# A change to a kernel

A Trainium2 kernel in raw Bass. Each change is traced through the code before it is run; then its result is given, and at the end why.

## The inputs

From the reference program:

~~~python
D_MODEL = 1024
BATCH = 1
SEQ = 512
DEPTH = 2
N_MIXERS = 2
EPS = 1e-6
NEG_INF = -1e30
FORCE_SCORE = 1e9
N_HEADS = 16
HEAD_DIM = 64
N_KV_GROUPS = 4
HEADS_PER_GROUP = N_HEADS // N_KV_GROUPS
ATTN_WIDTH = N_HEADS * HEAD_DIM
KV_WIDTH = N_KV_GROUPS * HEAD_DIM
CMP_BLOCK = 32
CMP_STRIDE = 16
CMP_HIDDEN = 256
SEL_BLOCK = 64
SEL_TOPK = 16
WINDOW = 512
Q_BLOCK = 64
NSA_IN = ATTN_WIDTH + 6 * KV_WIDTH + 3 * N_HEADS + ATTN_WIDTH
SSM_WIDTH = D_MODEL
SSM_GROUP = 16
SSM_GROUPS = SSM_WIDTH // SSM_GROUP
SSM_STATE = 64
SCAN_CHUNK = 128
DT_MIN = 1e-3
DT_MAX = 1e-1
SB_HEADS = 8
SB_HEAD_DIM = 64
SB_WIDTH = SB_HEADS * SB_HEAD_DIM
RET_HEADS = 4
RET_HEAD_DIM = 128
RET_WIDTH = RET_HEADS * RET_HEAD_DIM
EVEN_IN = 3 * SB_WIDTH + 4 * RET_WIDTH
GLA_HEADS = 4
GLA_DK = 128
GLA_DV = 256
GLA_K_WIDTH = GLA_HEADS * GLA_DK
GLA_V_WIDTH = GLA_HEADS * GLA_DV
GLA_GATE_RANK = 16
GLA_GATE_TAU = 16.0
ODD_IN = 2 * GLA_K_WIDTH + 2 * GLA_V_WIDTH + GLA_GATE_RANK
D_FF = 2816
def setup_inputs(seed=0):
    out = dict(first_inputs(seed))
    for name, value in second_inputs(seed + 1).items():
        if name != "x":
            out[name + "_2"] = value
    return out
def setup_inputs(seed=0):
    import zlib
    import numpy as np
    out = dict(_drawn_inputs(seed))
    spreads = {}
    factors = {'l0_norm': 4.307,
     'l0_cmp_k_pe': 8.0,
     'l0_cmp_v_pe': 8.0,
     'l1_norm': 5.506,
     'l1_lambda_re': 34.076,
     'l1_b_re': 2.893,
     'l1_b_im': 2.874,
     'l1_c_re': 2.891,
     'l1_c_im': 2.887,
     'sb_q_gain_2': 8.0,
     'sb_k_gain_2': 8.0,
     'ret_out_gain_2': 4.869,
     'gla_b_alpha_2': 3.188,
     'gla_out_gain_2': 20.199,
     'ffn_conv_b_2': 7.995,
     'ffn_norm_g_2': 3.989}
    for name, (base, spread) in spreads.items():
        noise = np.random.default_rng([zlib.crc32(name.encode()), seed]).standard_normal(out[name].shape)
        drawn = base * np.exp(spread * noise) if base else spread * noise
        out[name] = __import__('jax').numpy.asarray(drawn.astype(out[name].dtype))
    for name, factor in factors.items():
        out[name] = (out[name] * factor).astype(out[name].dtype)
    return out
~~~

## The kernel

This version passes the check below. Parts that the changes do not touch are left out, as marked.

~~~python
from contextlib import ExitStack
import numpy as np
import concourse.bass as bass
from concourse import mybir
F32 = mybir.dt.float32
F32R = mybir.dt.float32r
ALU = mybir.AluOpType
ACT = mybir.ActivationFunctionType
AX = mybir.AxisListType
ds = bass.ds
P = 128
S = 512
D = 1024
KC = D // P
EPS = 1e-6
DFF = 2816
FT = DFF // P
RING = 4
SLAB = KC * P
N_NSA, N_S5, N_FINAL, N_MIX0, N_FFN0, N_MIX1, N_FFN1 = range(7)
NORMS = 7
LOG_EXP = "natural_log_exp_and_others"
STAGES = [("nsa_kv", 8, 1), ("cmp", 8, 2), ("nsa_rest", 20, 1), ("nsa_out", 8, 1),
          ("s5_in", 16, 1), ("s5_glu", 16, 1), ("s5_out", 8, 1),
          ("even_in", 28, 1), ("even_out", 8, 1), ("up0", 2 * FT, 1), ("down0", 24, 3),
          ("odd_in", 24, 1), ("odd_out", 8, 1), ("up1", 2 * FT, 1), ("down1", 24, 3)]
def plan(names):
    t0, o0, n, t, o = {}, {}, {}, 0, 0
    for name, tiles, per_output in STAGES:
        if name not in names:
            continue
        t0[name], o0[name], n[name] = t, o, tiles
        t, o = t + tiles, o + tiles // per_output
    return t0, o0, n, t
def build(nc, A, out, names=tuple(s[0] for s in STAGES)):
    T0, O0, NT, TILES = plan(names)
    norms = [n for n, stage in enumerate(("nsa_kv", "s5_in", "s5_in", "even_in", "up0", "odd_in", "up1"))
             if stage in names]
    ORDER = {key: n for n, key in enumerate(norms)}
    with ExitStack() as ctx:
        def sb(name, shape, dt=F32):
            return ctx.enter_context(nc.sbuf_tensor(name, shape, dt))
        def sem(name):
            return ctx.enter_context(nc.semaphore(name))
        psum = ctx.enter_context(nc.psum_tensor("bank", [P, 8, S], F32))
# ... lines 46 to 51 stand in the diff
        raw = sb("raw", [P, RING, SLAB])
        whi = sb("whi", [P, 2, SLAB], F32R)
        wlo = sb("wlo", [P, 2, SLAB], F32R)
        tables = sb("tables", [P, A["tables"].shape[1]])
        gains = sb("gains", [P, NORMS, KC])
        sq = sb("sq", [P, 2, S])
# ... lines 58 to 67 stand in the diff
        eps2c = tables[:, 2 * P + 1:2 * P + 2]
        in_group = tables[:, 2 * P + 8:2 * P + 40]
        base = (nc.sbuf_base + 63) // 64 * 64
        used = [base]
        def at(name, shape, dt=F32, offset=None):
            size = int(np.prod(shape[1:])) * 4
            offset = used[0] if offset is None else offset
            used[0] = offset + (size + 63) // 64 * 64
            assert used[0] <= nc.sbuf_usable_end, (name, used[0])
            return nc.alloc_sbuf_tensor_at(name, shape, dt, offset=offset)
        w_landed = [sem(f"w_landed{s}") for s in range(RING)]
        w_hi = sem("w_hi")
        w_lo = sem("w_lo")
        tile_done = sem("tile_done")
        acc_free = [sem("acc_free0"), sem("acc_free1")]
        loaded = sem("loaded")
        x_landed = [sem("x_landed0"), sem("x_landed1")]
        sq_ready = sem("sq_ready")
        ss_done = sem("ss_done")
        ln_ready = sem("ln_ready")
        rstd_ready = sem("rstd_ready")
        norm_f = sem("norm_f")
        norm_hi = sem("norm_hi")
        norm_lo = sem("norm_lo")
        z_scaled = sem("z_scaled")
        out_written = sem("out_written")
        sq_sum = sem("sq_sum")
        def sp_stream(sp):
            sp.dma_start(raw[:, 0, :], A["weights"][0]).then_inc(w_landed[0], 16)
            for half in range(2):
                sp.dma_start(h[:, 4 * half:4 * half + 4, :], A["x"][:, 4 * half:4 * half + 4, :]).then_inc(x_landed[half], 16)
            for t in range(1, RING):
                sp.dma_start(raw[:, t, :], A["weights"][t]).then_inc(w_landed[t], 16)
            first = T0["s5_in"] + KC if "s5_in" in names else TILES
            sp_tiles(sp, 1, first // RING)
            if first < TILES:
                for part in range(3):
                    sp_blocks(sp, part)
                    for slot in ((0,), (1, 2, 3), ())[part]:
                        sp.wait_ge(w_lo, first + slot - RING + 1)
                        sp.dma_start(raw[:, slot, :], A["weights"][first + slot]).then_inc(w_landed[slot], 16)
                sp_tiles(sp, first // RING + 1, TILES // RING)
        def sp_tiles(sp, first, last):
            with sp.Fori(first, last) as i:
                for s in range(RING):
                    sp.wait_ge(w_lo, i * RING + (s - RING + 1))
                    sp.dma_start(raw[:, s, :], A["weights"][ds(i * RING + s, 1)]
                                 .rearrange("a p n -> (a p) n")).then_inc(w_landed[s], 16)
        BLOCKS_OF = ((0, 1), (1, 4), (4, KC))
        def sp_blocks(sp, part):
            first, last = BLOCKS_OF[part]
            sp.wait_ge(s_su, last)
            for q in range(4):
                for r in range(4):
                    sp.dma_start(sz[32 * r:32 * r + 32, first:last, q * P:(q + 1) * P],
                                 su[32 * q:32 * q + 32, first:last, r * P:(r + 1) * P]).then_inc(s_ub[part], 16)
        def pool_low(pool, t):
            pool.wait_ge(w_hi, t + 1)
            nc.gpsimd.tensor_tensor(wlo[:, t % 2, :], raw[:, t % RING, :], whi[:, t % 2, :].bitcast(F32),
                                    ALU.subtract).then_inc(w_lo, 1)
        def pool_stream(pool, first, last):
            while first < last and first % RING:
                pool_low(pool, first)
                first += 1
            if last - first >= RING:
                with pool.Fori(0, (last - first) // RING) as i:
                    for s in range(RING):
                        pool.wait_ge(w_hi, i * RING + (first + s + 1))
                        nc.gpsimd.tensor_tensor(wlo[:, s % 2, :], raw[:, s, :], whi[:, s % 2, :].bitcast(F32),
                                                ALU.subtract).then_inc(w_lo, 1)
            for t in range(last - (last - first) % RING, last):
                pool_low(pool, t)
        def split_tile(dve, t_of_4, group, first=False):
            dve.wait_ge(w_landed[t_of_4], (group + 1) * 16)
            nc.vector.tensor_copy(whi[:, t_of_4 % 2, :], raw[:, t_of_4, :]).then_inc(w_hi, 1)
        def product(pe, tiles, par, to, rhs_hi, rhs_lo, chunks, first, last, before=None):
            w_h, w_l = ([w[:, par, k * P:(k + 1) * P] for k in range(chunks)] for w in (whi, wlo))
            pe.wait_ge(w_hi, tiles)
            for k in range(chunks):
                if before is not None:
# ... lines 148 to 222 left out
        def act_rstd(act, n):
# ... lines 224 to 229 left out
            nc.scalar.activation(lnv[:], bank[4] if n == JOINED else ssum[:], ACT.Ln, bias=eps2c if n == JOINED else epsc,
# ... lines 231 to 235 left out
        def act_norm_split(act, n, to=None):
            with act.Fori(0, KC // 2) as i:
                for j in range(2):
                    act.wait_ge(norm_f, i * 2 + (SCALED[n] + j + 1))
                    nc.scalar.activation(chunk(xh, i * 2 + j), xf[:, j, :], ACT.Copy).then_inc(norm_hi, 1)
# ... lines 241 to 310 left out
        def act_residual(act, stage, n, beside=None):
            if beside is not None:
                beside()
            for m in range(KC):
                act.wait_ge(acc_free[m % 2], freed(O0[stage] + m))
                act_square(act, n, m)
                if n in UNSCALED:
                    nc.scalar.activation(xh[:, m, :], h[:, m, :], ACT.Copy,
                                         scale=gains[:, norms[n], m:m + 1]).then_inc(norm_hi, 1)
        used[0] = base
# ... lines 321 to 326 left out
        after_gate = used[0]
# ... lines 328 to 346 left out
        def act_ffn(act, layer):
# ... lines 348 to 354 left out
            for f in range(FT):
# ... lines 356 to 361 left out
                nc.scalar.activation(ghi[:, f, :], gf, ACT.Copy).then_inc(g_ready, 1)
# ... lines 363 to 400 left out
        used[0] = base
# ... lines 402 to 404 left out
        bdiag, later_key, before = (etab[:, j * P:(j + 1) * P] for j in range(3))
# ... lines 406 to 465 left out
        def act_take_turned(act, stage, skip, n, to, first):
            with act.Fori(0, n // 2) as i:
                for j in range(2):
                    act.wait_ge(tile_done, i * 2 + (T0[stage] + skip + j + 1))
                    nc.scalar.activation(sq[:, j, :], acc[j][:], ACT.Copy).then_inc(acc_free[j], 1)
                for j in range(2):
                    act.wait_ge(tv_turned, i * 2 + (TV0[stage] + j + 1))
                    nc.scalar.activation(tile_of(to, i * 2 + (first + j)), bank[2 + j][:], ACT.Copy).then_inc(tv_taken, 1)
# ... lines 474 to 496 left out
        def take_beside(act, stage, skip, i, per, r, to, scale=1.0, alone=None):
            act.wait_ge(tile_done, i * per + (T0[stage] + skip + r + 1))
            nc.scalar.activation(to(), (acc[(skip + r) % 2] if alone is None else alone)[:], ACT.Copy, scale=scale).then_inc(acc_free[(skip + r) % 2], 1)
        def act_take(act, stage, skip, n, to, index=lambda i, j: i * 2 + j, func=ACT.Copy):
# ... lines 501 to 600 left out
        def act_head_rstd(act, i):
            for j in range(2):
                act.wait_ge(e_ms, 2 * i + j + 1)
                nc.scalar.activation(er[:, j, :], bank[2 + j][:], ACT.Ln, bias=(e64eps, epsc)[j],
# ... lines 605 to 620 left out
        def act_stick(act, i):
# ... lines 622 to 640 left out
            nc.scalar.activation(ev[:], bank[7][:], ACT.Copy).then_inc(tv_taken, 1)
# ... lines 642 to 656 left out
            nc.scalar.activation(rvt[:], bank[4][:], ACT.Copy).then_inc(tv_taken, 1)
# ... lines 658 to 660 left out
            nc.scalar.activation(eo_h[:, i, :], bank[7][:], ACT.Copy).then_inc(e_oh, 1)
# ... lines 662 to 823 left out
        def act_retention(act, i):
# ... lines 825 to 830 left out
            nc.scalar.activation(ea[:, 1, :], bank[5][:], ACT.Ln, bias=epsc, scale=1.0 / P).then_inc(r_ln, 1)
# ... lines 832 to 836 left out
            nc.scalar.activation(eo_h[:, 4 + i, :], rmix[:], ACT.Copy).then_inc(r_hi, 1)
# ... lines 838 to 867 left out
        used[0] = base
# ... lines 869 to 872 left out
        work = used[0]
        used[0] = base
        x2 = [[at(f"x2_{kv}{part}", [P, 5, S + 16], F32R) for part in "hl"] for kv in "kv"]
        assert used[0] <= work
        used[0] = work
        kvc = [at(f"kvc_{part}", [P, 4, S], F32R) for part in "hl"]
        used[0] = work
# ... lines 880 to 1134 left out
        def act_first_norm(act):
            act_s5_pow2(act)
            act.wait_ge(loaded, 32)
            def high(m):
                nc.scalar.activation(xh[:, m, :], h[:, m, :], ACT.Copy,
# ... lines 1140 to 1151 left out
        def act_nsa(act):
            def high(u):
                act.wait_ge(acc_free[u % 2], freed(O0["nsa_kv"] + u))
                nc.scalar.activation(kvc[0][:, u, :], bank[4 + u % 2], ACT.Copy).then_inc(n_kvh, 1)
# ... lines 1156 to 1163 left out
            def scaled_high(k):
                act.wait_ge(norm_f, k + 1)
                nc.scalar.activation(xh[:, k, :], bank[4 + k % 2], ACT.Copy).then_inc(norm_hi, 1)
            def hidden(o):
                act.wait_ge(tile_done, T0["cmp"] + 2 * o + 2)
                nc.scalar.activation(cbias[:, o:o + 1], acc[o % 2][:, 4 * NW:4 * NW + 1], ACT.Copy).then_inc(n_cb, 1)
# ... lines 1170 to 1177 left out
            nc.scalar.activation(bank[6], rstd[:], ACT.Copy).then_inc(n_gs, 1)
# ... lines 1179 to 1196 left out
            for hd in range(2):
                cols = bank[2][64 * hd:64 * hd + 64, 0:P].rearrange("p (j h n) -> p j h n", j=2, h=2)
                nc.scalar.activation(kcb[64 * hd:64 * hd + 64, :, hd, :], cols[:, :, hd, :], ACT.Copy).then_inc(n_cc, 1)
            for hd in range(2):
                nc.scalar.activation(vcb[NW * hd:NW * hd + NW, :, 64 * hd:64 * hd + 64],
                                     bank[3][NW * hd:NW * hd + NW, 0:P].rearrange("n (j d) -> n j d", j=2),
                                     ACT.Copy).then_inc(n_cc, 1)
# ... lines 1204 to 1212 left out
        def act_nsa_q(act, i):
# ... lines 1214 to 1217 left out
            nc.scalar.activation(qst[:, i % 2, :], acc[0][:], ACT.Copy, scale=0.125).then_inc(acc_free[r % 2], 1)
# ... lines 1219 to 1225 left out
        def act_nsa_hi(act, i):
            act.wait_ge(n_mix, i + 1)
            nc.scalar.activation(nh[:, i, :], nmix[:], ACT.Copy).then_inc(n_hi, 1)
# ... lines 1229 to 1233 left out
        def act_cmp_take(act, i, of):
            act.wait_ge(n_ct, i + 1)
            nc.scalar.activation(cpt[:], of[0:2 * NW, :], ACT.Copy).then_inc(n_cta, 1)
# ... lines 1237 to 1245 left out
        def act_turned(act, M, br):
            w = (M % QB + 1) * P
            act.wait_ge(n_t, 4 * M + 2 * br + 2)
            nc.scalar.activation(probt[:, br, 1, 0:w], bank[7][:, 0:w], ACT.Copy).then_inc(n_pa, 1)
# ... lines 1250 to 1475 left out
        used[0] = base
# ... lines 1477 to 1495 left out
        used[0] = after_gate
# ... lines 1497 to 1644 left out
        def act_take_values(act, e, i):
            act.wait_ge(tv_turned, TV0["odd_in"] + 2 * i + e + 1)
            nc.scalar.activation(vo[:, e, :], bank[2 + e][:], ACT.Copy).then_inc(tv_taken, 1)
# ... lines 1648 to 1665 left out
        def act_odd_head(act, i):
            act.wait_ge(o_tr, i + 1)
            nc.scalar.activation(kdt[:], bank[5][:], ACT.Copy).then_inc(o_kt, 1)
# ... lines 1669 to 1676 left out
            nc.scalar.activation(orr[:], bank[4][:], ACT.Ln, bias=epsc, scale=1.0 / 256).then_inc(o_ln, 1)
# ... lines 1678 to 1681 left out
            for e in range(2):
                act.wait_ge(o_mix, 2 * i + e + 1)
                nc.scalar.activation(ohi[:, 2 * i + e, :], omix[:, e, :], ACT.Copy).then_inc(o_hi, 1)
# ... lines 1685 to 1703 left out
            nc.vector.tensor_tensor(oe[:, 2, :].rearrange("p (c t) -> p c t", t=CH),
                                    c_i[:, :, CH - 1:CH].broadcast_to([P, NCH, CH]),
                                    oe[:, 1, :].rearrange("p (c t) -> p c t", t=CH), ALU.subtract).then_inc(o_df, 1)
        def dve_odd_split(dve, name, i):
            split_beside(dve, "odd_in", 0, 0, 4, odd_tile(name, i))
        def dve_odd_take(dve, name, i):
            dve_odd_split(dve, name, i)
            r = odd_tile(name, i)
            to = {"va": sq[:, 0, :], "vb": sq[:, 1, :], "ra": ogate[:, 0, :], "rb": ogate[:, 1, :]}[name]
            nc.vector.tensor_tensor(to, acc[r % 2][:], rstd[:], ALU.mult).then_inc(acc_free[r % 2], 1)
        def dve_decayed(dve, i):
            t = T0["odd_in"] + odd_tile("q", i)
            dve.wait_ge(o_e, 4 * i + 4)
            dve.wait_ge(tile_done, t + 1)
            nc.vector.scalar_tensor_tensor(qt[:], acc[0][:], float(P) ** -0.5, oe[:, 3, :],
                                           ALU.mult, ALU.mult).then_inc(acc_free[0], 1)
            dve_odd_split(dve, "q", i)
            dve.wait_ge(tile_done, t + 2)
            nc.vector.tensor_tensor(kt[:], acc[1][:], oe[:, 1, :], ALU.mult)
            nc.vector.tensor_tensor(kd[:], acc[1][:], oe[:, 2, :], ALU.mult).then_inc(acc_free[1], 1)
            dve_odd_split(dve, "k", i)
        def dve_odd(dve):
            nc.vector.memset(att[:], 0.0).then_inc(o_am, 1)
            dve.wait_ge(o_gmm, 2)
            dve.wait_ge(rstd_ready, ORDER[N_MIX1] + 1)
            nc.vector.tensor_tensor(gas[:], bank[2][0:16, :], rstd[0:16, :], ALU.mult).then_inc(o_ga, 1)
            dve_odd_take(dve, "va", 0)
            dve_alpha(dve, 0)
            dve_until_end(dve, 0)
            dve_alpha(dve, 1)
            dve_odd_take(dve, "vb", 0)
            dve_alpha(dve, 2)
            dve_alpha(dve, 3)
            dve_decayed(dve, 0)
            for i in range(4):
                dve_odd_head(dve, i)
        def dve_states(dve, i, chunks):
            for c in chunks:
                if c == 0:
                    nc.vector.tensor_copy(state[:, 0, :], of_chunk(c)).then_inc(o_s, 1)
                else:
                    dve.wait_ge(o_s, 7 * i + c)
                    nc.vector.scalar_tensor_tensor(state[:, c, :], state[:, c - 1, :],
                                                   oe[:, 0, (c + 1) * CH - 1:(c + 1) * CH], of_chunk(c),
                                                   ALU.mult, ALU.add).then_inc(o_s, 1)
        def dve_odd_head(dve, i):
            dve.wait_ge(o_at, i + 1)
            nc.vector.copy_predicated(att[:], causal.bitcast(mybir.dt.uint32), bank[4][:]).then_inc(o_am, 1)
            if i < 3:
                dve_until_end(dve, i + 1)
            dve_odd_take(dve, "ra", i)
            dve.wait_ge(o_c, 7 * i + 4)
            dve_states(dve, i, range(4))
            dve.wait_ge(o_c, 7 * i + 7)
            dve_states(dve, i, range(4, NCH - 1))
            dve_odd_take(dve, "rb", i)
            dve.wait_ge(o_sq, 3 * i + 2)
            nc.vector.tensor_tensor(osq[:, 1, :], osq[:, 0, :], bank[5], ALU.add).then_inc(o_sq, 1)
            dve.wait_ge(o_r, i + 1)
            for e in range(2):
                nc.vector.scalar_tensor_tensor(omix[:, e, :], bank[6 + e][:], obias[:, 4 + e:5 + e], orr[:],
                                               ALU.mult, ALU.mult).then_inc(o_m, 1)
            for e in range(2):
                dve.wait_ge(o_m, 2 * i + e + 1)
                nc.vector.tensor_tensor(omix[:, e, :], omix[:, e, :], ogate[:, e, :], ALU.mult).then_inc(o_mix, 1)
            if i < 3:
                dve_odd_take(dve, "va", i + 1)
            for e in range(2):
                dve.wait_ge(o_hi, 2 * i + e + 1)
                nc.vector.tensor_tensor(olo[:, 2 * i + e, :], omix[:, e, :], ohi[:, 2 * i + e, :].bitcast(F32),
                                        ALU.subtract).then_inc(o_lo, 1)
            if i < 3:
                dve_odd_take(dve, "vb", i + 1)
                dve_decayed(dve, i + 1)
        used[0] = base
        GP, LB, KB = 32, 4, S // 4
        NA, NB = 8, 16
        su = at("su", [P, KC, S])
        sz = at("sz", [P, KC, S])
        loop_base = used[0]
# ... lines 1784 to 1790 stand in the diff
        tables_base = used[0]
        tb = at("tb", [P, 2, GP, NB])
        ta = at("ta", [P, 2, GP, NA])
# ... lines 1794 to 1804 stand in the diff
        par = at("par", [P, 3, GP])
        spt = at("spt", [P, 22, GP])
        pw = at("pw", [P, 2, 9, GP])
        after_pw = used[0]
        twice = bank[4][:, 0:4 * KC * 8].rearrange("p (j f c q) -> p j f c q", j=4, f=KC, c=2)
        used[0] = after_pw
        sd = at("sd", [P, KC])
        dk = (ssq, lnv)
        kmask = sq[:, 1, 0:KB]
        xk = sq[:, 0, :].rearrange("p (l c) -> p l c", l=LB)
        yh = at("yh", [P, KC, S], F32R, offset=base)
        yl = at("yl", [P, KC, 18 * 64], F32R, offset=taps_base)[:, :, 0:S]
        used[0] = loop_base
        sg = at("sg", [P, S])
        g1 = at("g1", [P, S])
        g2 = at("g2", [P, S])
        assert used[0] <= taps_base
        used[0] = tables_base
        gh = at("gh", [P, KC, S], F32R)
        gl = at("gl", [P, KC, S], F32R)
        s_loaded = sem("s_loaded")
        s_bc = sem("s_bc")
        s_par = sem("s_par")
        s_pow2 = sem("s_pow2")
        s_ready = sem("s_ready")
        s_su = sem("s_su")
        s_ub = [sem(f"s_ub{j}") for j in range(3)]
        s_dk = sem("s_dk")
        s_xb = sem("s_xb")
        s_xc = sem("s_xc")
        s_tr = sem("s_tr")
        s_bt = sem("s_bt")
        s_k = sem("s_k")
        s_kd = sem("s_kd")
        s_lag = sem("s_lag")
        s_bu = sem("s_bu")
        s_e = sem("s_e")
        s_free = sem("s_free")
        s_r = sem("s_r")
        s_v = sem("s_v")
        s_q = sem("s_q")
        s_xim = sem("s_xim")
        s_y = sem("s_y")
        s_yo = sem("s_yo")
        s_gh = sem("s_gh")
        s_gl = sem("s_gl")
        s_silu = sem("s_silu")
        s_g2 = sem("s_g2")
        s_oh = sem("s_oh")
        s_ol = sem("s_ol")
        setup_steps = [0]
        FACT = [1.0, 1.0, 2.0, 6.0, 24.0, 120.0, 720.0, 5040.0, 40320.0, 362880.0]
        MAGIC = 1.5 * 2.0 ** 23
        def s5_early_loads(act):
            act.dma_start(par[:], A["s5_par"]).then_inc(s_loaded, 16)
        def act_s5_pow2(act):
            act.wait_ge(s_par, POW2_STEP)
            nc.scalar.activation(p2, kk, ACT.Exp, scale=float(np.log(2.0))).then_inc(s_pow2, 1)
        def act_s5_loads(act):
            act.wait_ge(n_mix, PAIRS)
            for slot, what in ((2 * LB - 2, "s5_b"), (8, "s5_c")):
                act.dma_start(taps[:, :, slot:slot + 2, :], A[what]).then_inc(s_bc, 16)
        def after_last(dve):
            if setup_steps[0]:
                dve.wait_ge(s_par, setup_steps[0])
            setup_steps[0] += 1
        def tt(dve, to, a, b, op):
            after_last(dve)
            nc.vector.tensor_tensor(to, a, b, op).then_inc(s_par, 1)
        def ts(dve, to, a, s1, s2, op1, op2):
            after_last(dve)
            nc.vector.tensor_scalar(to, a, s1, s2, op1, op2).then_inc(s_par, 1)
        def stt(dve, to, a, s1, b, op1, op2):
            after_last(dve)
            nc.vector.scalar_tensor_tensor(to, a, s1, b, op1, op2).then_inc(s_par, 1)
        lg_dt, lam_re, lam_im = (par[:, j, :] for j in range(3))
        (kk, rr, qq, p2, dt_, xx, ee, th, yy, mag4, ss, vv, mag, abim, nr, den, cre, cim, t1, t2, abre, mag2) = \
            (spt[:, j, :] for j in range(22))
        zz = xx
        squares, turned = spt[:, 18:20, :], spt[:, 2:4, :]
        POW2_STEP = 2
        def polynomial(dve, to, x, coefs):
            ts(dve, to, x, coefs[0], 0.0, ALU.mult, ALU.add)
            for c in coefs[1:]:
                stt(dve, to, to, c, x, ALU.add, ALU.mult)
        def s5_exponent(dve):
            dve.wait_ge(s_loaded, 16)
            ts(dve, kk, lg_dt, 1.4426950408889634, MAGIC, ALU.mult, ALU.add)
            ts(dve, kk, kk, -MAGIC, 0.0, ALU.add, ALU.add)
        def s5_fraction(dve):
# ... lines 1895 to 2080 left out
        def s5_chain(dve, g):
            a, b = sp_[:], sb_[:]
            x = bank[CHAIN].rearrange("p (c t) -> p c t", c=2)
            e_r, e_i = (se[:, g % 2, c:c + 1, :].broadcast_to([P, 2, 2 * KB]) for c in range(2))
# ... lines 2085 to 2106 left out
            nc.vector.tensor_tensor(sx[:, g % 2, 0, :, 1:], pairs[0][:, 0], pairs[1][:, 1], ALU.subtract)
            nc.vector.tensor_tensor(sx[:, g % 2, 1, :, 1:], pairs[0][:, 1], pairs[1][:, 0], ALU.add).then_inc(s_xim, 1)
        def dve_s5(dve):
            t0 = T0["s5_in"]
            for j in range(KC):
# ... lines 2112 to 2120 left out
                if j == 4:
                    for x in (xb[:], xc[:], sx[:, :, :, :, 0:1], xk, kmask[:, 0:1]):
# ... lines 2123 to 2140 left out
            tt(dve, gain_both, gains[:, N_FINAL, :], gains[:, N_MIX0, :], ALU.mult)
            tt(dve, gain_sq, gains[:, N_FINAL, :], gains[:, N_FINAL, :], ALU.mult)
            ts(dve, gain_sq, gain_sq, EPS, 0.0, ALU.add, ALU.add)
# ... lines 2144 to 2205 left out
        def pe_inputs(pe, g):
# ... lines 2207 to 2212 left out
            for c in range(2):
                for o in range(2):
                    q = 2 * (g % 2) + o
                    mm = nc.tensor.matmul(bank[2 + g % 2][:, (2 * c + o) * KB:(2 * c + o + 1) * KB], bt[:, 4 * c + q, :],
                                          ub[:, f, q * KB:(q + 1) * KB], start=True, stop=True)
            mm.then_inc(s_bu, 1)
        def pe_lags(pe, f):
# ... lines 2220 to 2222 left out
            for lag in range(LB):
                mm = nc.tensor.matmul(bank[6][:, lag * KB:], xk[:, lag, :], su[:, f, 0:(LB - lag) * KB],
                                      start=lag == 0, stop=False)
            mm.then_inc(s_lag, 1)
        def pe_states(pe, f):
            pe.wait_ge(s_xim, 2 * f + 2)
            for r in range(LB):
                for c in range(2):
                    for q in range(4):
                        rows = slice(32 * q, 32 * q + 32)
                        mm = nc.tensor.matmul(bank[6][rows, r * KB:(r + 1) * KB], xc[:, f % 2, r + 1, c, rows],
                                              sx[:, q // 2, c, q % 2, 0:KB], start=False, stop=r == LB - 1 and c == 1)
# ... lines 2235 to 2262 left out
                    else:
                        pe_kernels(pe, f + 1)
                for part in range(2 if g else 0):
                    product_beside(pe, "s5_in", 8, 0, 4, 4 * f + 2 * (g % 2) + part)
            t0, o0 = T0["s5_glu"], O0["s5_glu"]
            def glu(t, chunks):
                for k in chunks:
                    pe.wait_ge(s_gl, k + 1)
                    w_h, w_l = whi[:, t % 2, k * P:(k + 1) * P], wlo[:, t % 2, k * P:(k + 1) * P]
                    nc.tensor.matmul(bank[GLU[t % 4]][:], w_h, yh[:, k, :], start=k == 0, stop=False)
                    nc.tensor.matmul(bank[GLU[t % 4]][:], w_h, yl[:, k, :], start=False, stop=False)
                    mm = nc.tensor.matmul(bank[GLU[t % 4]][:], w_l, yh[:, k, :], start=False, stop=k == KC - 1)
                return mm
            for t in range(2):
                pe.wait_ge(w_lo, t0 + t + 1)
                pe.wait_ge(acc_free[t], (o0 + t) // 2 + 1)
                glu(t, range(KC - 1))
                if t == 0:
                    pe_states(pe, KC - 1)
            for t in range(2):
                glu(t, (KC - 1,)).then_inc(tile_done, 1)
            for t in range(2, 16):
                if t < 4:
                    pe.wait_ge(s_free, STEPS5)
                pe.wait_ge(acc_free[t % 2], (o0 + t) // 2)
                product(pe, t0 + t + 1, t % 2, bank[GLU[t % 4]][:], lambda k: yh[:, k, :], lambda k: yl[:, k, :],
                        KC, True, True).then_inc(tile_done, 1)
            pe_residual(pe, "s5_out", None, lambda k: pe.wait_ge(s_oh, k + 1), lambda k: pe.wait_ge(s_ol, k + 1), rhs=[(lambda k: gh[:, k, :], lambda k: gl[:, k, :])])
        def act_taps_in(act, f):
            if f:
                act.wait_ge(s_k, f)
                act.wait_ge(s_tr, 2 * f)
            for half in range(2):
                rows, cols = slice(64 * half, 64 * half + 64), slice(16 * half, 16 * half + 16)
                nc.scalar.activation(xb[rows].rearrange("p c q r h -> p r (c q) h")[:, :, :, cols],
                                     taps[rows, f, 0:8, :].rearrange("p (r c) (q h) -> p r (c q) h", r=LB, h=16),
                                     ACT.Copy).then_inc(s_xb, 1)
        def act_taps_out(act, f):
            if f >= 2:
                act.wait_ge(s_y, f - 1)
            for half in range(2):
                rows, cols = slice(64 * half, 64 * half + 64), slice(16 * half, 16 * half + 16)
                nc.scalar.activation(xc[rows, f % 2].rearrange("p j c (q w) -> p (j c q) w", w=32)[:, :, cols],
                                     taps[rows, f, 8:18, :].rearrange("p j (q c) -> p (j q) c", c=16), ACT.Copy).then_inc(s_xc, 1)
            if f:
                act.wait_ge(s_k, f)
            nc.scalar.activation(xd[:, 0:32], in_group, ACT.Copy, scale=sd[:, f:f + 1]).then_inc(s_xc, 1)
        def act_turned_taps(act, f):
            for c in range(2):
                act.wait_ge(s_tr, 2 * f + c + 1)
                if f:
                    act.wait_ge(s_bu, 2 * f)
                nc.scalar.activation(bt[:, 4 * c:4 * c + 4, :].rearrange("p j s -> p (j s)"), bank[TURN[c]][:],
                                     ACT.Copy).then_inc(s_bt, 1)
        def act_decay(act, g):
            if g >= 2:
                act.wait_ge(s_v, g - 1)
            for o in range(2):
                nc.scalar.activation(dk[g % 2][:].rearrange("p (c o t) -> p c o t", c=2, o=2)[:, :, o, :],
                                     kmask.rearrange("p (a t) -> p a t", a=1).broadcast_to([P, 2, KB]), ACT.Copy,
                                     scale=mag4[:, 2 * g + o:2 * g + o + 1]).then_inc(s_dk, 1)
        def act_kernels(act, f):
            act.wait_ge(s_k, f + 1)
            if f:
                act.wait_ge(s_lag, f)
            for q in range(4):
                rows = slice(32 * q, 32 * q + 32)
                nc.scalar.activation(xk[rows, :, rows], bank[KERN][rows, 0:LB * 32].rearrange("p (l c) -> p l c", l=LB),
                                     ACT.Copy).then_inc(s_kd, 1)
        def act_gelu(act, f):
            act.wait_ge(s_y, f + 1)
            if f >= 2:
                act.wait_ge(s_gl, f - 1)
            nc.scalar.activation(xf[:, f % 2, :].rearrange("p (t r) -> p r t", r=LB),
                                 bank[6][:].rearrange("p (r t) -> p r t", r=LB), ACT.Gelu_apprx_tanh).then_inc(s_yo, 1)
        def act_high(act, f):
            act.wait_ge(s_yo, f + 1)
            nc.scalar.activation(yh[:, f, :], xf[:, f % 2, :], ACT.Copy).then_inc(s_gh, 1)
        def act_s5(act):
            t0, o0 = T0["s5_in"], O0["s5_in"]
# ... lines 2343 to 2349 stand in the diff
                    act_taps_out(act, 0)
                    act_decay(act, 0)
                if j == 6:
                    act_turned_taps(act, 0)
            act_kernels(act, 0)
            act_taps_in(act, 1)
            act_decay(act, 1)
            for f in range(KC):
                if f:
                    act_gelu(act, f - 1)
                if f + 1 < KC:
                    act_turned_taps(act, f + 1)
                if f:
                    act_high(act, f - 1)
                if f + 1 < KC:
                    act_taps_out(act, f + 1)
                    act_decay(act, 2 * f + 2)
                    act_kernels(act, f + 1)
                if f + 2 < KC:
                    act_taps_in(act, f + 2)
                act.wait_ge(tile_done, t0 + 8 + f + 1)
                act.wait_ge(s_bu, 2 * f + 2)
                nc.scalar.activation(sz[:, f, :], acc[f % 2][:], ACT.Copy).then_inc(acc_free[f % 2], 1)
                if f + 1 < KC:
                    act_decay(act, 2 * f + 3)
            act_gelu(act, KC - 1)
            act_high(act, KC - 1)
            for f in range(KC):
                act.wait_ge(z_scaled, f + 1)
                nc.scalar.activation(sz[:, f, :], sz[:, f, :], ACT.Silu).then_inc(s_silu, 1)
            t0, o0 = T0["s5_glu"], O0["s5_glu"]
            for j in range(KC):
                act.wait_ge(tile_done, t0 + 2 * j + 2)
                if j:
                    act.wait_ge(acc_free[0], freed(o0 + 2 * j - 2))
                nc.scalar.activation(sg[:], bank[GLU[2 * j % 4 + 1]][:], ACT.Sigmoid).then_inc(acc_free[1], 1)
                act.wait_ge(s_g2, j + 1)
                nc.scalar.activation(gh[:, j, :], g2[:], ACT.Copy).then_inc(s_oh, 1)
        def act_s5_out(act):
            for m in range(KC):
                act.wait_ge(acc_free[m % 2], freed(O0["s5_out"] + m))
                act_square(act, JOINED - 1, m)
                nc.scalar.activation(xh[:, m, :], h[:, m, :], ACT.Copy, scale=gain_both[:, m:m + 1]).then_inc(norm_hi, 1)
        def dve_s5_out(dve):
            n, t0 = JOINED - 1, T0["s5_out"]
            def low(m):
                dve.wait_ge(norm_hi, HIGHS[JOINED] + m + 1)
                nc.vector.scalar_tensor_tensor(xl[:, m, :], h[:, m, :], gain_both[:, m:m + 1], xh[:, m, :].bitcast(F32),
                                               ALU.mult, ALU.subtract).then_inc(norm_lo, 1)
            def weighted(m):
                dve.wait_ge(sq_ready, SQB[n] + m + 1)
                if m == 0:
                    nc.vector.tensor_scalar(ssq_both, ssq[:], gain_sq[:, 0:1], 0.0, ALU.mult, ALU.add)
                    return
                if m == KC - 1:
                    dve.wait_ge(norm_lo, LOWS[JOINED] + KC + 2)
                else:
                    dve.wait_ge(acc_free[(m + 1) % 2], freed(O0["s5_out"] + m + 1))
                square = sq[:, 1, :] if m == KC - 1 else bank[5 + m % 2]
                add = nc.vector.scalar_tensor_tensor(ssq_both, square, gain_sq[:, m:m + 1], ssq_both, ALU.mult, ALU.add)
                if m == KC - 1:
                    add.then_inc(sq_sum, 1)
            for m in range(KC):
                dve.wait_ge(tile_done, t0 + m + 1)
                split_tile(dve, (t0 + m + 2) % 4, (t0 + m + 2) // 4)
                nc.vector.tensor_tensor(h[:, m, :], h[:, m, :], acc[m % 2][:], ALU.add).then_inc(acc_free[m % 2], 1)
                if m:
                    weighted(m - 1)
                if m >= 2:
                    dve_square_sum(dve, n, m - 1)
                if m:
                    low(m - 1)
            low(KC - 1)
            weighted(KC - 1)
        blocks = [(key, stage) for key, stage in ((N_NSA, "nsa"), (N_S5, "s5"), (N_FINAL, "final"), (N_MIX0, "even"), (N_FFN0, "ffn0"), (N_MIX1, "odd"), (N_FFN1, "ffn1"))
                  if key in norms]
        block = ctx.enter_context(nc.Block())
        @block.sync
        def _(sp):
            sp_stream(sp)
# ... lines 2430 to 2502 left out
        def _(dve):
            seeded = [acc_free[0], acc_free[1], norm_lo, norm_lo]
            nc.vector.memset(xf[:, 0, :], 0.0)
            for n, one in enumerate(seeded):
                nc.vector.memset(seedt[:, n:n + 1], 0.0).then_inc(one, 1)
# ... lines 2508 to 2581 left out
    before = p < c
# ... lines 2583 to 2663 left out
~~~

## The check

Each version is built for the chip and then run in the instruction-level simulator with its race detector on. The run must end, and the outputs must be finite and agree with the reference within bounds. A version can fail by a data race, a semaphore race, a deadlock, NaN or inf, wrong values, a read of memory that it has not written, or a refusal by the build. The simulator fills memory that was never written with NaN and refuses most reads of bytes that still belong to an earlier tile.

## Change 1, to the kernel above

~~~diff
--- before.py
+++ after.py
@@ -46,6 +46,7 @@
         bank = [psum[:, b, :] for b in range(8)]
         acc = bank[0:2]
         ssum = bank[7]
+        sb("front", [P, 32])
         h = sb("h", [P, KC, S])
         xh = sb("xh", [P, KC, S], F32R)
         xl = sb("xl", [P, KC, S], F32R)
@@ -58,10 +59,10 @@
         xf = sb("xf", [P, 2, S])
         lnv = sb("lnv", [P, S])
         rstd = sb("rstd", [P, S])
-        seedt = sb("seedt", [P, 64])
+        seedt = sb("seedt", [P, 32])
         ssq = sb("ssq", [P, S])
         both, ssq_both = xf[:, 1, :], xf[:, 0, :]
-        gain_both, gain_sq = seedt[:, 8:16], seedt[:, 16:24]
+        gain_both, gain_sq = seedt[:, 4:12], seedt[:, 12:20]
         ones = tables[:, 0:P]
         ident = tables[:, P:2 * P]
         epsc = tables[:, 2 * P:2 * P + 1]
@@ -1784,7 +1785,7 @@
         se = at("se", [P, 2, 2, 2 * KB])
         sp_ = at("sp_", [P, 2, 2 * KB])
         sb_ = at("sb_", [P, 2, 2 * KB])
-        sx = at("sx", [P, 2, 2, 2, 1 + KB])
+        bt = at("bt", [P, 8, P])
         assert used[0] >= work
         taps_base = used[0]
         taps = at("taps", [P, KC, 18, 4 * 16])
@@ -1794,11 +1795,11 @@
         setmp = at("setmp", [P, 2, 2 * KB])
         xb_base = used[0]
         xb = at("xb", [P, 2, 4, LB, 32])
-        bt = at("bt", [P, 8, P])
-        after_bt = used[0]
+        sx = at("sx", [P, 2, 2, 2, 1 + KB])
+        after_sx = used[0]
         wtmp = at("wtmp", [P, 2, S], offset=xb_base)
-        assert used[0] <= after_bt
-        used[0] = after_bt
+        assert used[0] <= after_sx
+        used[0] = after_sx
         ub = sz
         xc = at("xc", [P, 2, 5, 2, P])
         xd = at("xd", [P, P])
@@ -2343,7 +2344,7 @@
             for j in range(KC):
                 act.wait_ge(tile_done, t0 + j + 1)
                 act.wait_ge(acc_free[j % 2], freed(o0 + j))
-                nc.scalar.activation(seedt[:, 40 + j:41 + j], epsc, ACT.Copy).then_inc(s_su, 1)
+                nc.scalar.activation(seedt[:, 20 + j:21 + j], epsc, ACT.Copy).then_inc(s_su, 1)
                 if j == 5:
                     act.wait_ge(s_ready, 1)
                     act_taps_in(act, 0)
~~~

### Trace

1. The diff, in order.
   - `sb("front", [P, 32])` adds 128 bytes per partition ahead of `h`; nothing printed touches it.
   - `seedt` goes from 64 to 32 columns. `gain_both` moves from 8:16 to 4:12 and `gain_sq` from 16:24 to 12:20.
   - In the S5 layout, `bt` takes the place of `sx` below `taps_base`.
   - `sx` takes the place of `bt` after `xb`, and `after_bt` becomes `after_sx`.
   - The dummy ACT write beside the `s_su` increment moves from columns 40+j to 20+j.

2. Front and the general shift. `front` is 32*4 = 128 bytes, and `seedt` falls from 256 to 128 bytes. The tensors from `h` to `rstd` move up 128 bytes, and `seedt` starts 128 higher and ends where it ended before. `ssq` and everything after it, `nc.sbuf_base` included, keep their addresses. All starts remain multiples of 4, so fp32 operands stay element aligned. The space total is unchanged here. `front` is never read, so its NaN fill reaches nothing.

3. Columns of `seedt`. The seeds use `seedt[:, n:n + 1]` for n = 0..3. `gain_both` is 4..11, `gain_sq` is 12..19, and the ACT copy for j = 0, 4, 7 writes 20, 24, 27. The ranges are disjoint and end below 32. Could ACT's copy meet DVE's gain writes unordered? At the new columns they share no byte, so no order is needed. The readers `gain_both[:, m:m + 1]` and `gain_sq[:, m:m + 1]` with m up to 7 reach columns 11 and 19. DVE writes both through `tt` and `ts` under the same names before `dve_s5_out`. Any use of `seedt` in omitted lines is not visible.

4. Sizes in the S5 layout, relative to `base`. `su` and `sz` take 16384 each, so `loop_base` = 32768. `se` is 2*2*256*4 = 4096; `sp_` and `sb_` are 2048 each, reaching 40960. `sx` was 8*129*4 = 4128, rounded to 4160, giving the old `taps_base` 45120. `bt` is 8*128*4 = 4096, giving the new one 45056. `taps` (8*18*64*4 = 36864) now ends at 81920, against 81984.

5. Does `assert used[0] >= work` still hold? It now tests 45056. From the printed lines `work` is at least the end of `x2`: 4 * 5*528*4 = 42240. The old version proves `work` <= 45120. The build would refuse only if `work` were exactly 45120, the one multiple of 64 above 45056 that is still allowed. The tiles that set it are left out, so this stays open as a narrow possibility.

6. The upper part, relative to the new `tables_base`. `tb` takes 4096, `ta` 2048, `setmp` 2048, so `xb_base` = 8192. `xb` is 4096, to 12288, and `sx` runs 12288..16448. `wtmp` is 2*512*4 = 4096 at `xb_base`, ending at 12288, so it passes `<= after_sx` and does not touch `sx`. The extra 64 bytes cancel the lost 64: `xc`, `xd`, `par`, `spt`, `pw` and `sd` keep their absolute addresses. Their relative end becomes 16448+10240+512+384+2816+2304+64 = 32768. The top of this layout does not grow.

7. New overlaps for `bt`. `sg`, `g1`, `g2` cover `loop_base` to +6144, while `bt` starts at +8192. There is no shared byte, and the assert against `taps_base` (6144 <= 12288) holds. `yl` starts at `taps_base`, right after `bt` ends. ACT writes `bt` at j == 6 of `s5_in`, later than DVE's memset of the former tenant at j == 4. Rewrites are guarded by `act.wait_ge(s_bu, 2 * f)`, whose increment rides on the last matmul of `pe_inputs`. The slot change leaves that guard meaningful.

8. New overlaps for `sx`. `gh` covers relative 0..16384 and `gl` 16384..32768. Thus `gh[:, 6, :]` (12288..14336) and `gh[:, 7, :]` (14336..16384) lie on `sx`, and the last 64 bytes of the slot of `sx`, padding included, are under `gl[:, 0, :]`. In the old layout `bt` lay there, whose last reads come earlier. Can a gate output overwrite `sx` while `pe_states(pe, KC - 1)` reads it?

9. PE's order is `glu(0, range(KC - 1))`, `pe_states(pe, KC - 1)`, `glu(1, range(KC - 1))`, then `glu(t, (KC - 1,)).then_inc(tile_done, 1)` for t = 0, 1. ACT writes `gh[:, 0, :]` only after `act.wait_ge(tile_done, t0 + 2 * j + 2)` at j = 0, so after both increments. The Trainium skill's page "TensorE: Matmul & The Clock Gate" states that matmuls start and end in program order. Those increments therefore follow every matmul of `pe_states(7)` that reads `sx`. At j = 6 and 7 the threshold is t0+14 and t0+16, later still.

10. `gl[:, 0, :]` starts on the tail of `sx`. The writer of `gl` is in omitted lines. Its value is the low part of `gh`, with `s_oh` published only after `gh[:, 0, :]` is written. Subtracting that high part requires it to exist, which places the write beyond the same `tile_done`. DVE's own last `sx` write precedes the `s_xim` increment that `pe_states` waits for at 2f+2 = 16, so the chain covers writes as well as reads.

11. First contents of `sx`. The memset of `sx[:, :, :, :, 0:1]` stays in the j == 4 list, and the chain writes `1:`. Its neighbours `xb` and `xc` are memset in the same list on both sides of it, so no tile of the previous phase is met only at `sx`. A later `wtmp` write cannot spoil the zero column, since `wtmp` stops at 12288.

12. `tb`, `ta`, `setmp` and `taps` move down 64 bytes. Whether an attention tile ends within those 64 bytes while setup runs depends on omitted allocations. Nothing printed shows one. References to `after_bt` in the printed code are all renamed.

13. Weighing. No printed line gives a fault. The riskiest new access is ACT's write of `gh` over `sx`, closed by `act.wait_ge(tile_done, t0 + 2 * j + 2)` with `pe_states` ahead of those increments on PE. What remains are narrow chances: an assert missing by 64 bytes, or an unseen `seedt` column. A pass is the likely result.

Verdict before the run: it passes the check (chance of passing: 79 in 100).

### Result

The version passed the check. It also gave the right result on a Trainium2 chip.

## Why change 1 passed

A near version read memory that it had not written, or went out of bounds:

~~~text
RuntimeError: Attempt to read data for sbuf tensor par_144 (id: 116) accessed memory that's potentially conflicting with
  - nmix_107 (line 78, 
~~~

From that version to this one:

~~~diff
--- before.py
+++ after.py
@@ -1796,8 +1796,9 @@
         xb_base = used[0]
         xb = at("xb", [P, 2, 4, LB, 32])
-        after_xb = used[0]
+        sx = at("sx", [P, 2, 2, 2, 1 + KB])
+        after_sx = used[0]
         wtmp = at("wtmp", [P, 2, S], offset=xb_base)
-        assert used[0] <= after_xb
-        used[0] = after_xb
+        assert used[0] <= after_sx
+        used[0] = after_sx
         ub = sz
         xc = at("xc", [P, 2, 5, 2, P])
@@ -1810,5 +1811,4 @@
         used[0] = after_pw
         sd = at("sd", [P, KC])
-        sx = at("sx", [P, 2, 2, 2, 1 + KB])
         dk = (ssq, lnv)
         kmask = sq[:, 1, 0:KB]
~~~

The tightest place is `par`. `s5_early_loads` issues its DMA with no wait in the function, and `act_first_norm` calls `act_s5_pow2` first. That Exp needs `kk`, which `s5_exponent` computes from `lg_dt`, a slice of `par`. `par` is also read after `dve_nsa` first writes `nmix` (`lam_im` in `s5_angles_reduced`), so `par` must sit clear of attention tiles such as `nmix`.

The line that keeps it clear is `sx = at("sx", [P, 2, 2, 2, 1 + KB])` placed after `xb`. `sx` takes 4160 bytes where `bt` took 4096, and the 64 extra bytes cancel the 64 that `bt` removes below `taps_base`. Relative to `base`, `par` starts at 81920 + 27200 = 109120. The passing kernel had 81984 + 27136 = 109120.

In the near version `sx` followed `sd`. If the rest matched this version, `par` started at 81920 + 23040 = 104960, lower by 4160. The message reports a read of `par` that potentially conflicts with `nmix`, and the differing lines are exactly those that moved `par`. The message names no instruction, so the reader is left open. The rule, that bytes of two tiles live together must not overlap, comes from the message and the check's terms. The place of `nmix` is not printed.

The trace in hindsight. Step 6 decided it: "keep their absolute addresses" holds on recount. It never tied that to the early load of `par`, the real risk, so the main reason is only half stated. Step 7 is false in "later than DVE's memset of the former tenant": the j == 4 list clears `sx` at its new place after `xb`, and does not write the slot `bt` now holds. Step 11 guessed that memsets of `xb` and `xc` show the gap between them free; a tile could lie wholly within it. Steps 3, 5, 10 and 12 left points to unprinted lines. The build settles step 5's assert; the simulator pass settles the 64-byte downward move and the j == 4 memset of `sx` for the checker, and the chip gave the right result.

To carry over. When tiles trade places in an overlaid SBUF layout, recompute the absolute address of every later tile, and first of any that is loaded or used while the previous phase's tiles are still live.
